# A change to a kernel

A Trainium2 kernel in raw Bass. Each change is traced through the code before it is run; then its result is given, and at the end why.

## The inputs

From the reference program:

~~~python
D_MODEL = 2048
BATCH = 1
SEQ = 256
DEPTH = 1
CHUNK = 64
H_A = 8
DK_A = 128
DV_A = 128
D_A = H_A * DK_A
H_B = 8
DH_B = 128
D_B = H_B * DH_B
N_PAST_CHUNKS = 8
BAND = N_PAST_CHUNKS + 1
REL_FUTURE = CHUNK - 1
REL_PAST = 2 * CHUNK - 1
N_REL = REL_FUTURE + REL_PAST + 1
D_FF = -(-8 * D_MODEL // (3 * 256)) * 256
N_IN = 4 * D_A + 3 * D_B + 2 * D_MODEL
EPS = 1e-6
N_MIXERS = 3
EXPAND = 2
D_INNER = EXPAND * D_MODEL
CHUNK_2 = 128
A_GROUPS = 8
A_GROUP_DIM = D_INNER // A_GROUPS
B_GROUPS = 8
B_GROUP_DIM = D_INNER // B_GROUPS
POOL_WINDOWS = (2, 4, 8, 16)
C_GROUPS = len(POOL_WINDOWS)
C_GROUP_DIM = D_INNER // C_GROUPS
_drawn_inputs = setup_inputs
def setup_inputs(seed=0):
    out = dict(first_inputs(seed))
    for name, value in second_inputs(seed + 1).items():
        if name != "x":
            out[name + "_2"] = value
    return out
def setup_inputs(seed=0):
    import zlib
    import numpy as np
    out = dict(_drawn_inputs(seed))
    spreads = {}
    factors = {'b_gate': 8.0,
     'norm_mix': 5.113,
     'norm_ffn': 15.246,
     'hgrn_lb_logits': 2.679,
     'hgrn_out_gain': 7.382,
     'q_gain': 8.0,
     'k_gain': 8.0,
     'rel_bias': 22.373,
     'a_v_gain_2': 59.624,
     'a_norm_2': 8.0,
     'a_b_s_2': 8.0}
    for name, (base, spread) in spreads.items():
        noise = np.random.default_rng([zlib.crc32(name.encode()), seed]).standard_normal(out[name].shape)
        drawn = base * np.exp(spread * noise) if base else spread * noise
        out[name] = __import__('jax').numpy.asarray(drawn.astype(out[name].dtype))
    for name, factor in factors.items():
        out[name] = (out[name] * factor).astype(out[name].dtype)
    return out
~~~

## The kernel

This version passes the check below. Parts that the changes do not touch are left out, as marked.

~~~python
from contextlib import ExitStack
import concourse.bass as bass
from concourse import mybir
ALU = mybir.AluOpType
ACT = mybir.ActivationFunctionType
F32 = mybir.dt.float32
F32R = mybir.dt.float32r
AX_X = mybir.AxisListType.X
P = 128
T = 256
TB = T // P
D = 2048
DT = D // P
H = 8
DH = 128
DM = H * DH
CHUNK = 64
N_REL = 191
REL_FUTURE = CHUNK - 1
FF = 5632
FT = FF // P
E2 = 4096
ET = E2 // P
G = 8
EPS = 1e-6
NEG = -3.0e38
LN_MIN = 2.0 ** -64
NB = 512
UK = 2
RING = 4
LEVELS = 8
MASKED = 7
EXT = 384
class Segment:
    def __init__(self, weights, form, steps, rows, first, stride, operand):
        self.w, self.form, self.steps, self.units = weights, form, steps, rows // (UK * P)
        self.first, self.stride = first, stride
        self.operand = operand
        self.pair = 2 * self.units
        assert self.pair % RING == 0
class Chain:
    def __init__(self, eng, sem):
        self.eng, self.sem, self.base, self.step, self.at = eng, sem, 0, 0, 0
    def value(self):
        return self.at + self.base if not self.step else self.step[0] * self.step[1] + (self.base + self.at)
    def link(self, instruction):
        instruction.then_inc(self.sem, 1)
        self.at += 1
        self.eng.wait_ge(self.sem, self.value())
    def enter(self, i, per):
        self.base, self.at, self.step = self.base + self.at, 0, (i, per)
    def leave(self, steps):
        assert self.at == self.step[1], (self.at, self.step[1])
        self.base, self.at, self.step = self.base + steps * self.step[1], 0, 0
def build(nc, x, w_in, b_gate, norm_mix, norm_ffn, lb_logits, out_gain, q_gain, k_gain, rel_bias,
# ... lines 56 to 58 left out
    with ctx:
        top = [(nc.sbuf_base + 63) // 64 * 64]
        def at(name, shape, offset, dt=F32):
            return nc.alloc_sbuf_tensor_at(name, [P] + shape, dt, offset=offset)
        def size(shape):
            n = 4
            for s in shape:
                n *= s
            return n
        def new(name, shape, dt=F32):
            offset = top[0]
            top[0] += (size(shape) + 31) // 32 * 32
            return at(name, shape, offset, dt)
        raw = new("raw", [RING, UK, NB])
        w_hi = new("w_hi", [RING, UK, NB], F32R)
        w_lo = new("w_lo", [RING, UK, NB], F32R)
        a_at = top[0]
        a_hi = new("a_hi", [DT, T], F32R)
        a_lo = new("a_lo", [DT, T], F32R)
        x_t = new("x_t", [DT, T])
        x_fin = at("x_fin", [TB, D], a_at)
        gain_fin = at("gain_fin", [D], a_at + size([TB, D]))
        shared = top[0]
        top[0] += 88 * 1024
        KB = 1024
        qf = at("qf", [2 * H, T], shared)
        q_a = qf[:, 0:H]
        f_a = qf[:, H:2 * H]
# ... lines 87 to 111 left out
        wide4 = wide[:].rearrange("p a t -> p (a t)")
# ... lines 113 to 139 left out
        eps_c, gq_c = small[:, 0:1], small[:, 1:2]
        ssx, rx = small[:, 2:4], small[:, 4:6]
        mneg, psum_, rsum = small[:, 6:8], small[:, 8:10], small[:, 10:12]
        rv, rf = small[:, 12:14], small[:, 14:16]
        ssv = small[:, 16:32].rearrange("p (b g) -> p b g", b=TB)
        ssf = small[:, 32:40].rearrange("p (b g) -> p b g", b=TB)
        tot = small[:, 40:42]
        mpos = small[:, 42:44]
# ... lines 148 to 150 left out
        gp = ctx.enter_context(nc.psum_tensor("gp", [P, 2, 2, NB], F32))
        mx = ctx.enter_context(nc.psum_tensor("mx", [P, 4, NB], F32))
        ext = nc.dram_tensor("ext", [H, EXT], F32, kind="Internal").ap()
        hankel = nc.dram_tensor("hankel", [H, P, T], F32, kind="Internal").ap()
        def sem(name):
            return ctx.enter_context(nc.semaphore(name))
# ... lines 157 to 159 left out
        unit_used = sem("unit_used")
# ... lines 161 to 164 left out
        scale_ready = sem("scale_ready")
# ... lines 166 to 186 left out
        sums = sem("sums")
# ... lines 188 to 190 left out
        evac_v = sem("evac_v")
# ... lines 192 to 224 left out
        sv_used = sem("sv_used")
        v_one_in = sem("v_one_in")
        mixer_ready = sem("mixer_ready")
        fin_turned = sem("fin_turned")
        fin_copied = sem("fin_copied")
        gain_in = sem("gain_in")
        out_ready = sem("out_ready")
        out_done = sem("out_done")
        a_op, ff_op, y_op = (a_hi, a_lo), (ff_hi, ff_lo), (y_hi, y_lo)
        ya_op, m_op = (ya_hi, ya_lo), (m_hi, m_lo)
        S = [
            Segment(w_in, "T", 2, D, (0, NB), 2 * NB, a_op),
            Segment(w_in, "N", 2, D, (2 * DM, 2 * DM + NB), 4 * DM, a_op),
# ... lines 238 to 248 left out
        QF, IV, GQK, GATES, PROJ_A, PROJ_B, OUT, FFN_IN, FFN_OUT, V_IN, UG_IN, Y_OUT = range(len(S))
        unit0, block0 = [0], [0]
# ... lines 251 to 253 left out
        OPS = {QF: DT, PROJ_A: H, PROJ_B: H, OUT: DT, FFN_IN: DT, FFN_OUT: FT, V_IN: DT, Y_OUT: ET}
        ALONE = (QF, FFN_IN, FFN_OUT, V_IN, Y_OUT)
# ... lines 256 to 260 left out
        def after(k, i, units):
            return i * S[k].pair + (unit0[k] + units)
        block = ctx.enter_context(nc.Block())
        @block.sync
        def _(sp):
            for b in range(TB):
                sp.dma_start(x_tok[:, b], x[b * P:(b + 1) * P, :]).then_inc(x_in[b], 16)
            def load(k, i):
                s = S[k]
                for j in range(s.pair):
                    if (k, i) != (0, 0) or j >= RING:
                        sp.wait_ge(lo_ready, after(k, i, j + 1 - RING))
                    u = j % s.units
                    c = s.first[j // s.units]
                    src = s.w[u * UK * P:(u + 1) * UK * P, bass.ds(i * s.stride + c, NB)]
                    sp.dma_start(raw[:, j % RING], src.rearrange("(k p) n -> p k n", p=P)).then_inc(
                        raw_in[j % RING], 16)
            load(0, 0)
            with sp.Fori(1, S[0].steps) as i:
                load(0, i)
            for k in range(1, len(S)):
                with sp.Fori(0, S[k].steps) as i:
                    load(k, i)
            sp.wait_ge(unit_used, unit0[Y_OUT])
            sp.dma_start(gain_fin[:], final_norm.partition_broadcast(P)).then_inc(gain_in, 16)
            for b in range(TB):
                sp.wait_ge(out_ready, b + 1)
                sp.dma_start(out[b * P:(b + 1) * P, :], x_fin[:, b]).then_inc(out_done, 16)
            sp.wait_ge(out_done, 16 * TB)
        @block.gpsimd
        def _(pool):
            own = Chain(pool, gp_self)
            own.link(pool.memset(ident[:], 0.0))
            own.link(pool.memset(flip[:], 0.0))
            pool.affine_select(out=ident[:], in_=ident[:], compare_op=ALU.not_equal, fill=1.0, base=0,
# ... lines 296 to 320 left out
            def weigh(h, buf):
                pool.wait_ge(e_ready, h + 1)
                pool.tensor_copy(key_head[buf][:], keys[:, bass.ds(h, 1)].rearrange("p a t -> p (a t)")).then_inc(head_ready, 1)
                for l in range(LEVELS):
                    w = 1 << l
                    two = decay[buf][:, l].rearrange("p (b h j) -> p b h j", h=2, j=w)
                    qh = q_a[:, bass.ds(h, 1)].rearrange("p a (b h j) -> p (a b) h j", h=2, j=w)
                    kh = keys[:, bass.ds(h, 1)].rearrange("p a (b h j) -> p (a b) h j", h=2, j=w)
                    pool.tensor_tensor(two[:, :, 1, :], two[:, :, 1, :], qh[:, :, 1, :], ALU.mult)
                    last = pool.tensor_tensor(two[:, :, 0, :], two[:, :, 0, :], kh[:, :, 0, :], ALU.mult)
                last.then_inc(qk_ready, 1)
            def head_values(h, which):
                pool.wait_ge(pv_done, h + (H * which + 1))
                pool.tensor_copy(v_head[:], val[:, which, :, bass.ds(h * DH, DH)]).then_inc(v_ready, 1)
# ... lines 335 to 356 left out
            pool.dma_start(ws_raw[:], a_w_s.rearrange("g p q -> p g q")).then_inc(ws_in, 16)
            pool.wait_ge(sums, 1)
            pool.dma_start(bs_all[:].rearrange("p g n -> p (g n)"), a_b_s.partition_broadcast(P)).then_inc(bs_in, 16)
            with pool.Fori(0, G) as g:
                pool.wait_ge(sv_done, g + 1)
                pool.tensor_copy(v_one[:], v_g[:, bass.ds(g, 1)].rearrange("p a b n -> p (a b) n")).then_inc(v_one_in, 1)
        @block.scalar
        def _(act):
            own = Chain(act, act_self)
            def split(slot, use, used):
                act.wait_ge(raw_in[slot], use)
                if used is not None:
                    act.wait_ge(unit_used, used)
                act.activation(w_hi[:, slot], raw[:, slot], ACT.Copy).then_inc(hi_ready, 1)
            def step(k, i, evac, last=False, mid=None):
                s = S[k]
                for j in range(s.pair):
                    if not (last and j >= s.pair - RING):
                        n = unit0[k] + RING + j
                        split(j % RING, i * (16 * s.pair // RING) + 16 * (n // RING + 1),
                              after(k, i, j + 1))
                    if j % s.units == s.units - 1:
                        b = j // s.units
                        act.wait_ge(unit_used, after(k, i, j + 1))
                        evac(i, b)
                    if mid is not None:
                        mid(i, j)
            def run(k, evac, per=0, final=False, mid=None, begin=0, end=None):
                steps = (S[k].steps if end is None else end) - final
                if steps - begin == 1 and not final:
                    step(k, begin, evac, mid=mid)
                    return
                with act.Fori(begin, steps) as i:
                    own.enter(i - begin if begin else i, per)
                    step(k, i, evac, mid=mid)
                    own.leave(steps - begin)
                if final:
                    step(k, steps, evac, last=True)
            def none(i, b):
                pass
            act.dma_start(vec_rows[0:DT, 0], norm_mix.rearrange("(r n) -> r n", n=P)).then_inc(gain_mix_in, 16)
            act.wait_ge(x_in[0], 16)
            own.link(act.activation(wide4, x_tok[:, 0], ACT.Square, accum_out=ssx[:, 0:1]))
            act.wait_ge(vec_ready, 1)
            for g in range(8):
                act.wait_ge(turned, g + 1)
                for m in (2 * g, 2 * g + 1):
                    act.activation(a_hi[:, m], mx[:, g % 4, (m % 2) * T:(m % 2 + 1) * T], ACT.Copy, scale=col(GAIN_MIX + m))
                act.activation(x_t[:, 2 * g:2 * g + 2].rearrange("p m t -> p (m t)"), mx[:, g % 4], ACT.Copy).then_inc(
                    turned_out, 1)
                if g % 2:
# ... lines 408 to 411 left out
            act.sem_inc(exp_done, 1)
            def rms(dst, src, dim):
                return act.activation(dst, src, ACT.Sqrt, scale=1.0 / dim, bias=eps_c[0:dst.shape[0]])
            def x_root(i, j):
                if j == 1:
                    own.link(act.activation(wide4, x_tok[:, 1], ACT.Square, accum_out=ssx[:, 1:2]))
                if j == 2:
                    rms(rx, ssx, D).then_inc(x_rooted, 1)
            run(QF, none, mid=x_root, end=1)
            run(QF, none, begin=1)
            act.wait_ge(x_inverse, 1)
            def copied(k):
                for b in range(2):
                    act.wait_ge(bank_free[b], 1 + block0[k + 1] // 2)
            def decay_exp(h, buf):
                act.wait_ge(z_ready, h + 1)
                act.activation(decay[buf][:], decay[buf][:], ACT.Exp).then_inc(e_ready, 1)
            def hgrn_first(i, j):
                if j == 0:
                    copied(QF)
                    act.activation(wide[:], q_a, ACT.Sigmoid).then_inc(sig_ready, 1)
                if j == 1:
                    act.activation(f_a, f_a, ACT.Sigmoid).then_inc(sig_ready, 1)
                if j == 4:
                    act.wait_ge(pre_ready, 1)
                    act.activation(f_a, f_a, ACT.Ln).then_inc(ln_ready, 1)
                if j == 11:
                    decay_exp(0, 0)
            def val_out(i, b):
                for t in range(TB):
                    ins = act.activation(val[:, bass.ds(i, 1), t, b * NB:(b + 1) * NB].rearrange("p a n -> p (a n)"), gp[:, b, t],
                                         ACT.Copy, scale=rx[:, t:t + 1])
                ins.then_inc(bank_free[b], 1)
            run(IV, val_out, mid=hgrn_first, end=1)
            run(IV, val_out, begin=1)
            def cross_copy(h):
                act.wait_ge(prod_done, h * 3 + 4)
                act.wait_ge(pv_done, h + 1)
                act.activation(p_t[:, P:2 * P], mx[:, 3, 0:P], ACT.Copy).then_inc(cross_copied, 1)
            def hgrn(i, j):
                h, u, b = i * 2 + j // 8, j % 8, j // 8
                if u == 2 and not (isinstance(i, int) and b == 1):
                    decay_exp(h + 1, 1 - b)
                if u == 5:
                    cross_copy(h)
                if u == 7:
                    act.wait_ge(pv_done, h + 2)
                    act.activation(q_a[:, bass.ds(h, 1)].rearrange("p a t -> p (a t)"), mx[:, 3, T:2 * T], ACT.Copy).then_inc(o_copied, 1)
            run(GQK, none, mid=hgrn)
            def gate_sigmoid(i, tile0):
                for m in range(4):
                    one = gates[:, bass.ds(tile0 + m, 1)]
                    ins = act.activation(one, one, ACT.Sigmoid, bias=vec[:, 0, bass.ds(tile0 + (B_GATE + m), 1)])
                ins.then_inc(gates_ready, 1)
            def gates_before(i, half):
                act.wait_ge(bank_free[half], i + (block0[GATES] // 2 + 1))
                gate_sigmoid(i, i * 8 + (4 * half - 8))
            def squares(r):
                if r:
                    act.wait_ge(ms_done, r)
                act.activation(wide[:], (q_a, q_b, k_b)[r], ACT.Square).then_inc(sq_ready, 1)
            def hgrn_end(i, j):
                hgrn(i + 3, j)
                if j == 15:
                    copied(GQK)
                    act.wait_ge(o_copied, H + 1)
                    squares(0)
# ... lines 479 to 492 left out
            def attention(i, j):
# ... lines 494 to 501 left out
                if u == 2:
                    act.wait_ge(pt_done, h + 1)
                    act.activation(p_t[:], mx[:, 1, 0:3 * P], ACT.Copy).then_inc(pt_copied, 1)
                if u == 3:
                    act.wait_ge(pv_done, h + (H + 2))
                    act.activation(g_a[:, 1, bass.ds(h, 1)].rearrange("p a t -> p (a t)"), mx[:, 3, T:2 * T], ACT.Copy).then_inc(o_copied, 1)
            run(GATES, none, mid=hgrn_end, end=1)
            run(GATES, none, mid=norms, begin=1, end=2)
            run(GATES, none, mid=attention, begin=2)
            act.wait_ge(unit_used, unit0[PROJ_A])
            act.wait_ge(o_copied, 2 * H + 1)
            for c in range(2):
                act.activation(a_hi[:, 4 * c:4 * c + 4], q_b[:, 4 * c:4 * c + 4], ACT.Copy).then_inc(op_hi, 4)
            def last_gates(i, j):
                if j == 2:
                    for b in range(2):
                        act.wait_ge(bank_free[b], block0[GATES] // 2 + 1 + S[GATES].steps)
                    gate_sigmoid(i, i * 4 + (2 * DT - 8))
            run(PROJ_A, none, mid=last_gates)
            def merged(i, b):
                act.wait_ge(evac_v, i * 2 + (b + 1))
                act.activation(m_hi[:, bass.ds(i * 8 + 4 * b, 4)], gates[:, bass.ds(i * 8 + 4 * b, 4)], ACT.Copy).then_inc(op_hi, 4)
            run(PROJ_B, merged)
            def residual(r):
                def evac(i, b):
                    act.wait_ge(evac_v, i * 2 + (5 + 4 * r + b))
                    act.activation(wide[:, 0:4], x_t[:, bass.ds(i * 8 + 4 * b, 4)], ACT.Square).then_inc(sq_ready, 1)
                return evac
            def norm_root(i, j):
                if j == 2:
                    act.wait_ge(ms_done, 4)
                    rms(rstd[:, 0], mx[:, 2, 0:T], D).then_inc(rstd_ready, 1)
            run(OUT, residual(0))
            def ffn(i, b):
                if b == 0:
                    act.wait_ge(bank_free[0], i + (block0[FFN_IN] // 2 + 2))
                    act.activation(wide[:, 0:4], wide[:, 0:4], ACT.Silu).then_inc(gated, 1)
            run(FFN_IN, ffn, mid=norm_root, end=1)
            run(FFN_IN, ffn, begin=1)
            run(FFN_OUT, residual(1))
            def v_first(i, j):
                if j == 2:
                    act.wait_ge(ms_done, 6)
                    rms(rstd[:, 0], mx[:, 2, 0:T], D).then_inc(rstd_ready, 1)
                    rms(r_tok, mx[:, 3, 0:TB], D).then_inc(rstd_ready, 1)
                if j == 6:
                    act.wait_ge(scale_ready, 1)
            def v_out(i, b):
                for t in range(TB):
                    dst = v_g[:, bass.ds(i * 2 + b, 1), t].rearrange("p a n -> p (a n)")
                    own.link(act.activation(dst, gp[:, b, t], ACT.Gelu_apprx_tanh, scale=r_tok[:, t:t + 1]))
                for t in range(TB):
                    dst = v_g[:, bass.ds(i * 2 + b, 1), t].rearrange("p a n -> p (a n)")
                    ins = act.activation(wide4[:, t * NB:(t + 1) * NB], dst, ACT.Square,
                                         accum_out=ssv[:, t, bass.ds(i * 2 + b, 1)])
                own.link(ins)
                act.sem_inc(bank_free[b], 1)
# ... lines 559 to 563 left out
            def ug(i, b):
                if b == 0:
                    act.wait_ge(bank_free[0], i + (block0[UG_IN] // 2 + 2))
                    act.activation(u_act[:], u_act[:], ACT.Gelu_apprx_tanh).then_inc(gated, 1)
                else:
                    act.wait_ge(bank_free[1], i + (block0[UG_IN] // 2 + 2))
                    act.activation(g_act[:], g_act[:], ACT.Silu).then_inc(gated, 1)
            run(UG_IN, ug)
            def x_turned(i, j):
                g = j - 1
                if 0 <= g < 8:
                    act.wait_ge(fin_turned, g + 1)
                    b, c = g // 4, g % 4
                    act.activation(x_fin[:, b, c * NB:(c + 1) * NB], mx[:, g % 4], ACT.Copy).then_inc(fin_copied, 1)
            def fin(i, b):
                for t in range(TB):
                    if t == 0:
                        act.wait_ge(evac_v, i * 2 + (13 + b))
                    own.link(act.activation(wide4[:, 0:NB], x_fin[:, t, bass.ds(i * 2 * NB + b * NB, NB)], ACT.Square,
                                            accum_out=ssf[:, t, bass.ds(i * 2 + b, 1)]))
            run(Y_OUT, fin, per=4, final=True, mid=x_turned)
            act.sem_inc(sums, 1)
            act.wait_ge(sums2, 2)
            rms(rf, tot, D).then_inc(rstd_ready, 1)
        @block.vector
        def _(dve):
            own = Chain(dve, dve_self)
            def split(slot, n):
                dve.wait_ge(hi_ready, n)
                dve.tensor_tensor(w_lo[:, slot], raw[:, slot], w_hi[:, slot], ALU.subtract).then_inc(lo_ready, 1)
            def step(k, i, evac, last=False, mid=None):
                s = S[k]
                for j in range(s.pair):
                    if not (last and j >= s.pair - RING):
                        split(j % RING, after(k, i, RING + j + 1))
                    if j % s.units == s.units - 1:
                        b = j // s.units
                        dve.wait_ge(unit_used, after(k, i, j + 1))
                        evac(i, b)
                    if mid is not None:
                        mid(i, j)
            def run(k, evac, per=0, final=False, mid=None, begin=0, end=None):
                steps = (S[k].steps if end is None else end) - final
                if steps - begin == 1 and not final:
                    step(k, begin, evac, mid=mid)
                    return
                with dve.Fori(begin, steps) as i:
                    own.enter(i - begin if begin else i, per)
                    step(k, i, evac, mid=mid)
                    own.leave(steps - begin)
                if final:
                    step(k, steps, evac, last=True)
            def none(i, b):
                pass
            dve.memset(small[:, 0:1], EPS)
            dve.memset(gp[:, 0, 0, 0:1], 0.0).then_inc(bank_free[0], 1)
            dve.memset(gp[:, 1, 0, 0:1], 0.0).then_inc(bank_free[1], 1)
            dve.memset(ones[:], 1.0)
            own.link(dve.memset(pick, 0.0))
            dve.memset(pick[:, H - 1:H], 1.0)
            dve.wait_ge(vec_t, 1)
            dve.tensor_copy(vec[:, 0, 0:DT], gp[:, 1, 0, 0:DT]).then_inc(vec_ready, 1)
            dve.wait_ge(vec_ready, 1)
            for g in range(8):
# ... lines 628 to 636 left out
            e = REL_FUTURE + 1 + N_REL
            dve.tensor_copy(ext_sb[:, e:EXT], ext_sb[:, e - 1:e].broadcast_to([H, EXT - e])).then_inc(ext_made, 1)
            dve.wait_ge(vec_t, 2)
            dve.tensor_copy(vec[:, 0, DT:ROWS0], gp[:, 1, 0, DT:ROWS0])
# ... lines 641 to 652 left out
            dve.sem_inc(p_ready, 1)
            dve.sem_inc(sv_used, 1)
            def scaled(dst, b, factors=rstd):
                dve.tensor_tensor(dst, gp[:, b].rearrange("p a (c t) -> p (a c) t", c=2), factors[:].broadcast_to([P, 4, T]),
                                  ALU.mult).then_inc(bank_free[b], 1)
            def x_inverse_(i, j):
                if j == 3:
                    dve.wait_ge(x_rooted, 1)
                    own.link(dve.reciprocal(rx, rx))
                    for b in range(TB):
                        ins = dve.tensor_scalar(scan[:, b * P:(b + 1) * P], ident[:], rx[:, b:b + 1], None, ALU.mult)
                    ins.then_inc(x_inverse, 1)
                if j == 5:
                    dve.wait_ge(x_spread, 1)
                    own.link(dve.tensor_copy(r_x[:, 0], mx[:, 2, 0:T]))
            def qf_out(i, b):
                scaled(qf[:, bass.ds(i * 8 + 4 * b, 4)], b, r_x)
            run(QF, qf_out, mid=x_inverse_, end=1)
            run(QF, qf_out, begin=1)
            def decays(h, buf, part_):
# ... lines 673 to 685 left out
                if part_ == 1:
# ... lines 687 to 690 left out
                    own.link(dve.tensor_scalar(z[:, 0:c1], scan[:, 0:c1], scan[:, c1 - 1:c1], -1.0, ALU.subtract, ALU.mult))
                    dve.tensor_scalar(z[:, 0:c1], z[:, 0:c1], scan[:, c2 - 1:c2], None, ALU.add).then_inc(z_ready, 1)
            def sums_within(h):
                lf = f_a[:, bass.ds(h, 1)].rearrange("p a t -> p (a t)")
                for c in range(T // CHUNK):
                    c0, c1 = c * CHUNK, (c + 1) * CHUNK
                    ins = dve.tensor_tensor_scan(scan[:, c0:c1], ones[:, 0:CHUNK], lf[:, c0:c1], 0.0, ALU.mult, ALU.add)
                own.link(ins)
            def scores(h, b):
                dve.wait_ge(prod_done, h * 3 + (b + 2))
                dve.wait_ge(pv_done, h + 1)
                part8 = mx[:, 0:2].rearrange("p a n -> p (a n)")
                own.link(dve.tensor_tensor(masked[:].rearrange("p l t -> p (l t)"), part8[:, 0:MASKED * P],
                                           masks[:].rearrange("p l t -> p (l t)"), ALU.mult))
                dst = p_t[:, 2 * b * P:(2 * b + 1) * P]
                own.link(dve.tensor_reduce(dst, masked[:].rearrange("p l t -> p t l"), AX_X, ALU.add))
                dve.tensor_tensor(dst[0:CHUNK, CHUNK:P], dst[0:CHUNK, CHUNK:P],
                                  part8[0:CHUNK, MASKED * P:MASKED * P + CHUNK], ALU.add).then_inc(p_ready, 1)
# ... lines 709 to 727 left out
            def hgrn(i, j):
                h, u, b = i * 2 + j // 8, j % 8, j // 8
                if u in (0, 1) and not (isinstance(i, int) and b == 1):
                    if u == 0:
                        dve.wait_ge(prod_done, h * 3 + 1)
                    decays(h + 1, 1 - b, u)
                if u in (2, 5):
                    scores(h, u // 5)
            def gqk_out(i, b):
                scaled(g_a[:, bass.ds(i, 1), 4 * b:4 * b + 4].rearrange("p a c t -> p (a c) t"), b, r_x)
            run(GQK, gqk_out, per=12, mid=hgrn)
            def hgrn_end(i, j):
                hgrn(i + 3, j)
# ... lines 741 to 780 left out
            def gate_out(i, b):
                scaled(gates[:, bass.ds(i * 8 + 4 * b, 4)], b, r_x)
# ... lines 783 to 789 left out
            def proj_a(i, b):
                g4 = gates[:, bass.ds(i * 8 + 4 * b, 4)].rearrange("p (a c) t -> p a (c t)", a=2)
                dve.tensor_tensor(g4, gp[:, b], g4, ALU.mult).then_inc(bank_free[b], 1)
            def proj_b(i, b):
                ga = gates[:, bass.ds(i * 8 + 4 * b, 4)].rearrange("p (a c) t -> p a (c t)", a=2)
                gb = gates[:, bass.ds(i * 8 + (DT + 4 * b), 4)].rearrange("p (a c) t -> p a (c t)", a=2)
                own.link(dve.tensor_tensor(gb, gp[:, b], gb, ALU.mult))
                dve.sem_inc(bank_free[b], 1)
                own.link(dve.tensor_tensor(ga, ga, gb, ALU.add))
                dve.sem_inc(evac_v, 1)
                dve.wait_ge(op_hi, i * 8 + (hi0[OUT] + 4 * b + 4))
                four = bass.ds(i * 8 + 4 * b, 4)
                dve.tensor_tensor(m_lo[:, four], gates[:, four], m_hi[:, four].bitcast(F32), ALU.subtract).then_inc(op_ready, 4)
            dve.wait_ge(gates_ready, 2 * S[GATES].steps - 2)
            run(PROJ_A, proj_a)
            dve.wait_ge(gates_ready, 2 * S[GATES].steps)
            run(PROJ_B, proj_b, per=4)
            def residual(r, gain):
                def evac(i, b):
                    x4 = x_t[:, bass.ds(i * 8 + 4 * b, 4)].rearrange("p (a c) t -> p a (c t)", a=2)
                    own.link(dve.tensor_tensor(x4, gp[:, b], x4, ALU.add))
                    dve.sem_inc(evac_v, 1)
                    dve.sem_inc(bank_free[b], 1)
                    for m in range(4):
                        one = bass.ds(i * 8 + (4 * b + m), 1)
                        ins = dve.tensor_scalar(a_hi[:, one], x_t[:, one], vec[:, 0, bass.ds(i * 8 + (gain + 4 * b + m), 1)],
                                                None, ALU.mult)
                    own.link(ins)
                    for m in range(4):
                        one = bass.ds(i * 8 + (4 * b + m), 1)
                        ins = dve.scalar_tensor_tensor(out=a_lo[:, one], in0=x_t[:, one],
                                                       scalar=vec[:, 0, bass.ds(i * 8 + (gain + 4 * b + m), 1)],
                                                       in1=a_hi[:, one].bitcast(F32), op0=ALU.mult, op1=ALU.subtract)
                    ins.then_inc(op_ready, 4)
                    dve.wait_ge(sq_ready, i * 2 + (4 + 4 * r + b))
                    own.link(dve.tensor_reduce(part[:], wide[:, 0:4].rearrange("p m t -> p t m"), AX_X, ALU.add))
                    own.link(dve.tensor_tensor(total[:], total[:], part[:], ALU.add))
                return evac
            own.link(dve.memset(total[:], 0.0))
            run(OUT, residual(0, GAIN_FFN), per=8)
            dve.sem_inc(norm_part, 1)
            def norm_inverse(i, j):
                if j == 2:
                    dve.wait_ge(rstd_ready, 4)
                    own.link(dve.reciprocal(rstd[:], rstd[:]))
            def ffn(i, b):
                if b == 0:
                    scaled(wide[:, 0:4], 0)
                    return
                scaled(wide[:, 4:8], 1)
                dve.wait_ge(bank_free[1], i + (block0[FFN_IN] // 2 + 2))
                dve.wait_ge(gated, i + 1)
                own.link(dve.tensor_tensor(wide[:, 4:8], wide[:, 4:8], wide[:, 0:4], ALU.mult))
                own.link(dve.tensor_copy(ff_hi[:, bass.ds(i * 4, 4)], wide[:, 4:8]))
                dve.tensor_tensor(ff_lo[:, bass.ds(i * 4, 4)], wide[:, 4:8], ff_hi[:, bass.ds(i * 4, 4)].bitcast(F32),
                                  ALU.subtract).then_inc(op_ready, 4)
            run(FFN_IN, ffn, mid=norm_inverse, end=1)
            run(FFN_IN, ffn, per=2, begin=1)
            own.link(dve.memset(total[:], 0.0))
            run(FFN_OUT, residual(1, GAIN_A), per=8)
            dve.sem_inc(norm_part, 1)
            def v_first(i, j):
                if j == 2:
                    dve.wait_ge(rstd_ready, 6)
                    own.link(dve.reciprocal(rstd[:], rstd[:]))
                    dve.reciprocal(r_tok, r_tok).then_inc(scale_ready, 1)
            run(V_IN, none, mid=v_first, end=1)
            run(V_IN, none, begin=1)
            dve.wait_ge(sums, 1)
            own.link(dve.tensor_reduce(tot, ssv, AX_X, ALU.add))
            dve.sem_inc(sums2, 1)
# ... lines 861 to 868 left out
            def ug(i, b):
                if b == 0:
# ... lines 871 to 879 left out
                    dve.sem_inc(sv_used, 1)
                    dve.wait_ge(gated, i * 2 + (S[FFN_IN].steps + 1))
                    own.link(dve.tensor_tensor(y_one[:], y_one[:], u_act[:], ALU.mult))
                else:
                    scaled(g_act[:], 1)
                    dve.wait_ge(gated, i * 2 + (S[FFN_IN].steps + 2))
                    own.link(dve.tensor_tensor(y_one[:], y_one[:], g_act[:], ALU.mult))
                    own.link(dve.tensor_copy(y_hi[:, bass.ds(i * 4, 4)], y_one[:]))
                    dve.tensor_tensor(y_lo[:, bass.ds(i * 4, 4)], y_one[:], y_hi[:, bass.ds(i * 4, 4)].bitcast(F32),
                                      ALU.subtract).then_inc(op_ready, 4)
            run(UG_IN, ug, per=4)
            def fin(i, b):
                if not isinstance(i, int) and b == 0:
                    dve.wait_ge(fin_copied, 8)
                xf = x_fin[:, :, bass.ds(i * 2 * NB + b * NB, NB)]
                own.link(dve.tensor_tensor(xf, gp[:, b], xf, ALU.add))
                dve.sem_inc(evac_v, 1)
                dve.sem_inc(bank_free[b], 1)
            run(Y_OUT, fin, per=2, final=True)
            dve.wait_ge(sums, 2)
            own.link(dve.tensor_reduce(tot, ssf, AX_X, ALU.add))
            dve.sem_inc(sums2, 1)
            dve.wait_ge(rstd_ready, 8)
            own.link(dve.reciprocal(rf, rf))
            dve.wait_ge(gain_in, 16)
            for b in range(TB):
                dve.scalar_tensor_tensor(out=x_fin[:, b], in0=x_fin[:, b], scalar=rf[:, b:b + 1], in1=gain_fin[:],
                                         op0=ALU.mult, op1=ALU.mult).then_inc(out_ready, 1)
        @block.tensor
        def _(pe):
            def unit(k, i, j):
                s = S[k]
                hi, lo = s.operand
                b, u, slot = j // s.units, j % s.units, j % RING
                pe.wait_ge(lo_ready, after(k, i, j + 1))
                for kk in range(UK):
                    t = u * UK + kk
                    first = u == 0 and kk == 0
                    last = u == s.units - 1 and kk == UK - 1
                    for m in range(4 if s.form == "T" else 2):
                        for p, (wp, ap) in enumerate(((w_hi, hi), (w_hi, lo), (w_lo, hi))):
                            if s.form == "T":
                                out_ = gp[:, b, m // 2, (m % 2) * T:(m % 2 + 1) * T]
                                stat, mov = wp[:, slot, kk, m * P:(m + 1) * P], ap[:, t, :]
                                start = first and m % 2 == 0 and p == 0
                            else:
                                out_ = gp[:, b, m, :]
                                stat, mov = ap[:, t, m * P:(m + 1) * P], wp[:, slot, kk, :]
                                start = first and p == 0
                            ins = pe.matmul(out_, stat, mov, start=start, stop=last and p == 2, skip_group_check=True)
                ins.then_inc(unit_used, 1)
            def step(k, i, mid):
                s = S[k]
                for j in range(s.pair):
                    if j % s.units == 0:
                        b = j // s.units
                        pe.wait_ge(bank_free[b], i + (block0[k] // 2 + 1))
                    if k in OPS:
                        pe.wait_ge(op_ready, op0[k] + (j % s.units + 1) * UK)
                    unit(k, i, j)
                    if mid is not None:
                        mid(i, j)
            def run(k, mid=None, begin=0, end=None):
                end = S[k].steps if end is None else end
                if end - begin == 1:
                    step(k, begin, mid)
                    return
                with pe.Fori(begin, end) as i:
                    step(k, i, mid)
            pe.wait_ge(consts, 2)
            pe.wait_ge(bank_free[1], 1)
            pe.wait_ge(gain_mix_in, 16)
            pe.transpose(gp[:, 1, 0, 0:DT], vec_rows[0:DT, 0], ident[0:DT, 0:DT]).then_inc(vec_t, 1)
            for g in range(8):
                if g >= 4:
# ... lines 955 to 963 left out
            pe.wait_ge(vec_ready, 1)
            pe.transpose(gp[:, 1, 0, 0:ROWS0], vec_rows[0:ROWS0, 0], ident[0:ROWS0, 0:ROWS0])
            pe.transpose(gp[:, 1, 1, 0:ROWS1], vec_rows[0:ROWS1, 1], ident[0:ROWS1, 0:ROWS1]).then_inc(vec_t, 1)
            for credit in (prod_done, pv_done, s_done, sv_done):
                pe.sem_inc(credit, 1)
            def x_spread_(i, j):
                if j == 4:
                    pe.wait_ge(x_inverse, 1)
                    pe.matmul(mx[:, 2, 0:T], ones[:], scan[:], start=True, stop=True, skip_group_check=True).then_inc(x_spread, 1)
                if j == 6:
                    pe.wait_ge(vec_ready, 2)
            run(QF, mid=x_spread_, end=1)
            run(QF, begin=1)
            run(IV)
            def level_products(h, b, buf):
# ... lines 979 to 989 left out
                pe.matmul(part8[0:CHUNK, MASKED * P:MASKED * P + CHUNK], decay[buf][:, LEVELS - 2, c0:c0 + CHUNK],
                          decay[buf][:, LEVELS - 2, c0 + CHUNK:c0 + P], start=True, stop=True,
                          skip_group_check=True).then_inc(prod_done, 1)
            def values(h):
                pe.wait_ge(v_ready, h + 1)
                pe.wait_ge(o_copied, h + 1)
                pe.matmul(mx[:, 3, T:2 * T], v_head[:, 0], p_t[:, 0:T], start=True, stop=False, skip_group_check=True)
                pe.matmul(mx[:, 3, T + P:2 * T], v_head[:, 1], p_t[:, T:3 * P], start=False, stop=True,
                          skip_group_check=True).then_inc(pv_done, 1)
# ... lines 999 to 1012 left out
            def hgrn_end(i, j):
                hgrn(i + 3, j)
# ... lines 1015 to 1030 left out
            def attention(i, j):
                h, u = (i - 2) * 4 + j // 4, j % 4
                if u == 0:
# ... lines 1034 to 1044 left out
                    pe.matmul(s_[:, P:3 * P], q_head[:, P:T], kh, start=False, stop=True,
                              skip_group_check=True).then_inc(s_done, 1)
                if u == 2:
                    pe.wait_ge(pn_ready, h + 1)
# ... lines 1049 to 1058 left out
            run(PROJ_B)
            run(OUT)
            def norm_sum(r):
                pe.wait_ge(norm_part, r + 1)
                pe.matmul(mx[:, 2, 0:T], ones[:], total[:], start=True, stop=True, skip_group_check=True).then_inc(ms_done, 1)
            def norm_ffn_sum(i, j):
                if j == 1:
                    norm_sum(0)
            run(FFN_IN, mid=norm_ffn_sum, end=1)
            run(FFN_IN, begin=1)
            run(FFN_OUT)
            def v_first(i, j):
                if j == 1:
                    norm_sum(1)
                    for t in range(TB):
                        ins = pe.matmul(mx[:, 3, t:t + 1], total[:, t * P:(t + 1) * P], ones[:, 0:1], start=True,
                                        stop=True, skip_group_check=True)
                    ins.then_inc(ms_done, 1)
                if j == 6:
                    pe.wait_ge(ws_in, 16)
                    for g in range(G):
                        ins = pe.transpose(mx[:, g // 4, (g % 4) * P:(g % 4 + 1) * P], ws_raw[:, g], ident[:])
                    ins.then_inc(ws_turned, 1)
# ... lines 1082 to 1097 left out
            def x_turn(i, j):
                g = j - 1
                if not 0 <= g < 8:
                    return
                if g == 0:
                    pe.wait_ge(sv_used, G + 1)
                if g >= 4:
                    pe.wait_ge(fin_copied, g - 3)
                b, c = g // 4, g % 4
                for m in range(4):
                    ins = pe.transpose(mx[:, g % 4, m * P:(m + 1) * P], x_t[:, 4 * c + m, b * P:(b + 1) * P], ident[:])
                ins.then_inc(fin_turned, 1)
            run(Y_OUT, mid=x_turn, end=1)
            run(Y_OUT, begin=1)
def kernel(**inputs):
# ... lines 1113 to 1117 left out
    def given(name):
        a = np.ascontiguousarray(inputs[name])
        arrays[name + "_in"] = a
        return nc.dram_tensor(name + "_in", a.shape, F32, kind="ExternalInput").ap()
    one = lambda name: given(name)[0]
    out = nc.dram_tensor("result", [1, T, D], F32, kind="ExternalOutput").ap()
# ... lines 1124 to 1131 left out
~~~

## The check

Each version is built for the chip and then run in the instruction-level simulator with its race detector on. The run must end, and the outputs must be finite and agree with the reference within bounds. A version can fail by a data race, a semaphore race, a deadlock, NaN or inf, wrong values, a read of memory that it has not written, or a refusal by the build. The simulator fills memory that was never written with NaN and refuses most reads of bytes that still belong to an earlier tile.

## Change 1, to the kernel above

~~~diff
--- before.py
+++ after.py
@@ -77,7 +77,7 @@
         a_lo = new("a_lo", [DT, T], F32R)
         x_t = new("x_t", [DT, T])
         x_fin = at("x_fin", [TB, D], a_at)
-        gain_fin = at("gain_fin", [D], a_at + size([TB, D]))
+        gain_fin = at("gain_fin", [1, D], a_at + size([TB, D]))
         shared = top[0]
         top[0] += 88 * 1024
         KB = 1024
@@ -228,7 +228,9 @@
         fin_turned = sem("fin_turned")
         fin_copied = sem("fin_copied")
         gain_in = sem("gain_in")
-        out_ready = sem("out_ready")
+        fin_squared = sem("fin_squared")
+        rows_a = sem("rows_a")
+        rows_v = sem("rows_v")
         out_done = sem("out_done")
         a_op, ff_op, y_op = (a_hi, a_lo), (ff_hi, ff_lo), (y_hi, y_lo)
         ya_op, m_op = (ya_hi, ya_lo), (m_hi, m_lo)
@@ -282,11 +284,13 @@
                 with sp.Fori(0, S[k].steps) as i:
                     load(k, i)
             sp.wait_ge(unit_used, unit0[Y_OUT])
-            sp.dma_start(gain_fin[:], final_norm.partition_broadcast(P)).then_inc(gain_in, 16)
-            for b in range(TB):
-                sp.wait_ge(out_ready, b + 1)
-                sp.dma_start(out[b * P:(b + 1) * P, :], x_fin[:, b]).then_inc(out_done, 16)
-            sp.wait_ge(out_done, 16 * TB)
+            sp.dma_start(gain_fin[:, 0], final_norm.partition_broadcast(P)).then_inc(gain_in, 16)
+            for c in range(2):
+                half = slice(c * D // 2, (c + 1) * D // 2)
+                for b, rows in ((1, rows_v), (0, rows_a)):
+                    sp.wait_ge(rows, c + 1)
+                    sp.dma_start(out[b * P:(b + 1) * P, half], x_fin[:, b, half]).then_inc(out_done, 16)
+            sp.wait_ge(out_done, 16 * 2 * TB)
         @block.gpsimd
         def _(pool):
             own = Chain(pool, gp_self)
@@ -383,15 +387,15 @@
                         mid(i, j)
             def run(k, evac, per=0, final=False, mid=None, begin=0, end=None):
                 steps = (S[k].steps if end is None else end) - final
-                if steps - begin == 1 and not final:
+                if steps - begin == 1:
                     step(k, begin, evac, mid=mid)
-                    return
-                with act.Fori(begin, steps) as i:
-                    own.enter(i - begin if begin else i, per)
-                    step(k, i, evac, mid=mid)
-                    own.leave(steps - begin)
+                else:
+                    with act.Fori(begin, steps) as i:
+                        own.enter(i - begin if begin else i, per)
+                        step(k, i, evac, mid=mid)
+                        own.leave(steps - begin)
                 if final:
-                    step(k, steps, evac, last=True)
+                    step(k, steps, evac, last=True, mid=mid)
             def none(i, b):
                 pass
             act.dma_start(vec_rows[0:DT, 0], norm_mix.rearrange("(r n) -> r n", n=P)).then_inc(gain_mix_in, 16)
@@ -415,7 +419,7 @@
             def x_root(i, j):
                 if j == 1:
                     own.link(act.activation(wide4, x_tok[:, 1], ACT.Square, accum_out=ssx[:, 1:2]))
-                if j == 2:
+                if j == 3:
                     rms(rx, ssx, D).then_inc(x_rooted, 1)
             run(QF, none, mid=x_root, end=1)
             run(QF, none, begin=1)
@@ -528,7 +532,7 @@
                     act.activation(wide[:, 0:4], x_t[:, bass.ds(i * 8 + 4 * b, 4)], ACT.Square).then_inc(sq_ready, 1)
                 return evac
             def norm_root(i, j):
-                if j == 2:
+                if j == 4:
                     act.wait_ge(ms_done, 4)
                     rms(rstd[:, 0], mx[:, 2, 0:T], D).then_inc(rstd_ready, 1)
             run(OUT, residual(0))
@@ -540,7 +544,7 @@
             run(FFN_IN, ffn, begin=1)
             run(FFN_OUT, residual(1))
             def v_first(i, j):
-                if j == 2:
+                if j == 4:
                     act.wait_ge(ms_done, 6)
                     rms(rstd[:, 0], mx[:, 2, 0:T], D).then_inc(rstd_ready, 1)
                     rms(r_tok, mx[:, 3, 0:TB], D).then_inc(rstd_ready, 1)
@@ -571,20 +575,26 @@
             run(UG_IN, ug)
             def x_turned(i, j):
                 g = j - 1
-                if 0 <= g < 8:
+                if i == 0 and 0 <= g < 8:
                     act.wait_ge(fin_turned, g + 1)
                     b, c = g // 4, g % 4
                     act.activation(x_fin[:, b, c * NB:(c + 1) * NB], mx[:, g % 4], ACT.Copy).then_inc(fin_copied, 1)
+                if (i, j) == (1, 20):
+                    act.activation(mpos[:, 0:1], eps_c, ACT.Sqrt)
             def fin(i, b):
                 for t in range(TB):
-                    if t == 0:
-                        act.wait_ge(evac_v, i * 2 + (13 + b))
-                    own.link(act.activation(wide4[:, 0:NB], x_fin[:, t, bass.ds(i * 2 * NB + b * NB, NB)], ACT.Square,
-                                            accum_out=ssf[:, t, bass.ds(i * 2 + b, 1)]))
-            run(Y_OUT, fin, per=4, final=True, mid=x_turned)
-            act.sem_inc(sums, 1)
+                    act.wait_ge(evac_v, 13 + 2 * (2 * i + b) + t)
+                    ins = act.activation(wide4[:, t * NB:(t + 1) * NB], x_fin[:, t, (2 * i + b) * NB:(2 * i + b + 1) * NB],
+                                         ACT.Square, accum_out=ssf[:, t, 2 * i + b:2 * i + b + 1])
+                own.link(ins)
+                act.sem_inc(fin_squared, 1)
+            run(Y_OUT, fin, final=True, mid=x_turned)
             act.wait_ge(sums2, 2)
             rms(rf, tot, D).then_inc(rstd_ready, 1)
+            act.wait_ge(scale_ready, 2)
+            for c in range(2):
+                half = x_fin[:, 0, c * D // 2:(c + 1) * D // 2]
+                act.activation(half, half, ACT.Copy, scale=rf[:, 0:1]).then_inc(rows_a, 1)
         @block.vector
         def _(dve):
             own = Chain(dve, dve_self)
@@ -604,15 +614,15 @@
                         mid(i, j)
             def run(k, evac, per=0, final=False, mid=None, begin=0, end=None):
                 steps = (S[k].steps if end is None else end) - final
-                if steps - begin == 1 and not final:
+                if steps - begin == 1:
                     step(k, begin, evac, mid=mid)
-                    return
-                with dve.Fori(begin, steps) as i:
-                    own.enter(i - begin if begin else i, per)
-                    step(k, i, evac, mid=mid)
-                    own.leave(steps - begin)
+                else:
+                    with dve.Fori(begin, steps) as i:
+                        own.enter(i - begin if begin else i, per)
+                        step(k, i, evac, mid=mid)
+                        own.leave(steps - begin)
                 if final:
-                    step(k, steps, evac, last=True)
+                    step(k, steps, evac, last=True, mid=mid)
             def none(i, b):
                 pass
             dve.memset(small[:, 0:1], EPS)
@@ -656,13 +666,13 @@
                 dve.tensor_tensor(dst, gp[:, b].rearrange("p a (c t) -> p (a c) t", c=2), factors[:].broadcast_to([P, 4, T]),
                                   ALU.mult).then_inc(bank_free[b], 1)
             def x_inverse_(i, j):
-                if j == 3:
+                if j == 4:
                     dve.wait_ge(x_rooted, 1)
                     own.link(dve.reciprocal(rx, rx))
                     for b in range(TB):
                         ins = dve.tensor_scalar(scan[:, b * P:(b + 1) * P], ident[:], rx[:, b:b + 1], None, ALU.mult)
                     ins.then_inc(x_inverse, 1)
-                if j == 5:
+                if j == 6:
                     dve.wait_ge(x_spread, 1)
                     own.link(dve.tensor_copy(r_x[:, 0], mx[:, 2, 0:T]))
             def qf_out(i, b):
@@ -829,7 +839,7 @@
             run(OUT, residual(0, GAIN_FFN), per=8)
             dve.sem_inc(norm_part, 1)
             def norm_inverse(i, j):
-                if j == 2:
+                if j == 5:
                     dve.wait_ge(rstd_ready, 4)
                     own.link(dve.reciprocal(rstd[:], rstd[:]))
             def ffn(i, b):
@@ -849,7 +859,7 @@
             run(FFN_OUT, residual(1, GAIN_A), per=8)
             dve.sem_inc(norm_part, 1)
             def v_first(i, j):
-                if j == 2:
+                if j == 5:
                     dve.wait_ge(rstd_ready, 6)
                     own.link(dve.reciprocal(rstd[:], rstd[:]))
                     dve.reciprocal(r_tok, r_tok).then_inc(scale_ready, 1)
@@ -889,22 +899,34 @@
                                       ALU.subtract).then_inc(op_ready, 4)
             run(UG_IN, ug, per=4)
             def fin(i, b):
-                if not isinstance(i, int) and b == 0:
+                if (i, b) == (0, 0):
                     dve.wait_ge(fin_copied, 8)
-                xf = x_fin[:, :, bass.ds(i * 2 * NB + b * NB, NB)]
-                own.link(dve.tensor_tensor(xf, gp[:, b], xf, ALU.add))
-                dve.sem_inc(evac_v, 1)
+                for t in range(TB):
+                    xf = x_fin[:, t, (2 * i + b) * NB:(2 * i + b + 1) * NB]
+                    own.link(dve.tensor_tensor(xf, gp[:, b, t], xf, ALU.add))
+                    dve.sem_inc(evac_v, 1)
                 dve.sem_inc(bank_free[b], 1)
-            run(Y_OUT, fin, per=2, final=True)
-            dve.wait_ge(sums, 2)
+            def times_gain(n):
+                dve.wait_ge(fin_squared, n + 1)
+                cols = slice(n * NB, (n + 1) * NB)
+                return dve.tensor_tensor(x_fin[:, :, cols], x_fin[:, :, cols], gain_fin[:, :, cols].broadcast_to([P, TB, NB]), ALU.mult)
+            def fin_gain(i, j):
+                if (i, j) == (0, 24):
+                    dve.wait_ge(gain_in, 16)
+                    times_gain(0)
+                if i == 1 and j in (8, 24):
+                    times_gain(j // 16 + 1)
+            run(Y_OUT, fin, final=True, mid=fin_gain)
+            dve.wait_ge(fin_squared, 4)
             own.link(dve.tensor_reduce(tot, ssf, AX_X, ALU.add))
             dve.sem_inc(sums2, 1)
+            own.link(times_gain(3))
             dve.wait_ge(rstd_ready, 8)
             own.link(dve.reciprocal(rf, rf))
-            dve.wait_ge(gain_in, 16)
-            for b in range(TB):
-                dve.scalar_tensor_tensor(out=x_fin[:, b], in0=x_fin[:, b], scalar=rf[:, b:b + 1], in1=gain_fin[:],
-                                         op0=ALU.mult, op1=ALU.mult).then_inc(out_ready, 1)
+            dve.sem_inc(scale_ready, 1)
+            for c in range(2):
+                half = x_fin[:, 1, c * D // 2:(c + 1) * D // 2]
+                dve.tensor_scalar(half, half, rf[:, 1:2], None, ALU.mult).then_inc(rows_v, 1)
         @block.tensor
         def _(pe):
             def unit(k, i, j):
@@ -967,7 +989,7 @@
             for credit in (prod_done, pv_done, s_done, sv_done):
                 pe.sem_inc(credit, 1)
             def x_spread_(i, j):
-                if j == 4:
+                if j == 5:
                     pe.wait_ge(x_inverse, 1)
                     pe.matmul(mx[:, 2, 0:T], ones[:], scan[:], start=True, stop=True, skip_group_check=True).then_inc(x_spread, 1)
                 if j == 6:
@@ -1062,13 +1084,13 @@
                 pe.wait_ge(norm_part, r + 1)
                 pe.matmul(mx[:, 2, 0:T], ones[:], total[:], start=True, stop=True, skip_group_check=True).then_inc(ms_done, 1)
             def norm_ffn_sum(i, j):
-                if j == 1:
+                if j == 3:
                     norm_sum(0)
             run(FFN_IN, mid=norm_ffn_sum, end=1)
             run(FFN_IN, begin=1)
             run(FFN_OUT)
             def v_first(i, j):
-                if j == 1:
+                if j == 3:
                     norm_sum(1)
                     for t in range(TB):
                         ins = pe.matmul(mx[:, 3, t:t + 1], total[:, t * P:(t + 1) * P], ones[:, 0:1], start=True,
~~~

### Trace

1. The diff in order.
- `gain_fin` becomes shape [1, D] per partition, at the same offset `a_at + size([TB, D])`.
- New semaphores `fin_squared`, `rows_a`, `rows_v`; `out_ready` is gone.
- SP: gain DMA into `gain_fin[:, 0]`, then four half-row output DMAs and a final wait of 64 on `out_done`.
- ACT and DVE `run`: a single step is unrolled even with `final`, and `mid` reaches the last step.
- QF timing: `x_root` moves from 2 to 3, `x_inverse_` from 3 to 4 and 5 to 6, `x_spread_` from 4 to 5.
- FFN_IN and V_IN timing: PE goes from 1 to 3, ACT from 2 to 4, DVE from 2 to 5.
- ACT `x_turned` gets an `i == 0` guard and a Sqrt into `mpos[:, 0:1]`. `fin` now works per t on `evac_v`, and the tail scales x_fin token block 0.
- DVE `fin` works per t. New `times_gain`/`fin_gain` wait on `gain_in` and `fin_squared`; the tail scales block 1 and increments `scale_ready`.

2. Space and shapes. a_hi takes 16·256·4 = 16384 bytes and a_lo the same. x_fin takes 2·2048·4 = 16384 and gain_fin takes 8192 inside a_lo. Nothing grows. `gain_fin[:, 0]` is [P, D], which matches the broadcast source. `gain_fin[:, :, cols]` is [P, 1, 512] broadcast to [P, 2, 512], against x_fin[:, :, cols] of [P, 2, 512]. All are fp32 in SBUF, legal for VectorE.

3. QF timing. Could the shifted mids starve each other? ACT at j=3 needs unit_used for 4 units, then runs the root. DVE at j=4 waits x_rooted and gives x_inverse. PE after unit 5 waits x_inverse; unit 5 needed lo_ready 6, and DVE at j=4 has already given 9. DVE at j=6 needs hi_ready from ACT's split, which needs PE unit 6. That unit comes after the x_spread matmul, so `dve.wait_ge(x_spread, 1)` is met. With 8 units per block, r_x is ready before `qf_out` at j=7.

4. FFN_IN and V_IN timing. PE issues the norm sum after unit 3, ACT waits ms_done at j=4, and DVE waits rstd_ready at j=5, before the evacuation at j=7. ACT's split at j=4 waits for unit 4, which PE issues after the sum. In V_IN ACT waits `scale_ready` 1 at j=6, after DVE's j=5. No wait points backwards.

5. The `run` change. Columns 0..2047 in blocks of 2·NB = 1024 give Y_OUT 2 steps. With `final`, steps = 1, so step 0 and then step 1 run with integer i. Rows 4096 give 16 units per block and a pair of 32. Chain values stay `at + base` with no loop, so removing `per` is consistent.

6. `evac_v` counts. PROJ_B, OUT and FFN_OUT add 4 each, so 12. DVE now adds one per t: block n, t gives 13 + 2n + t. ACT waits `13 + 2 * (2 * i + b) + t`: 13, 14 at n=0 and 19, 20 at n=3. They match. The ACT accumulator writes are closed by `own.link(ins)` on the second activation of the FIFO engine before `fin_squared` rises.

7. `fin_gain` at (0, 24): `dve.wait_ge(gain_in, 16)`, now inside the Y_OUT step. Question: is the gain DMA issued by then? The only printed increment is on SP: `sp.dma_start(gain_fin[:, 0], ...).then_inc(gain_in, 16)`. In SP program order it stands after `for k in range(1, len(S))`, which includes both steps of Y_OUT, because Y_OUT is the last index in `range(len(S))`.

8. What those loads need: `sp.wait_ge(lo_ready, after(k, i, j + 1 - RING))`. Let U be unit0[Y_OUT].
- i=0, j=0 needs U − 3.
- i=0, j=31 needs U + 28.
- i=1, j=0 needs U + 32 − 3 = U + 29.
- i=1, j=1 needs U + 30.
- i=1, j=31 needs U + 60.

So SP issues the gain DMA only after lo_ready has reached U + 60.

9. What DVE has given at (0, 24). `split(j % RING, after(k, i, RING + j + 1))` at j=24 handles unit count U + 29 and increments lo_ready once. The count n on hi_ready is also the split's own ordinal, confirmed by PE's `pe.wait_ge(lo_ready, after(k, i, j + 1))` for unit j. Hence lo_ready is U + 29 when `mid` is called. DVE then blocks on gain_in, and its next split, at j=25, lies behind that wait.

10. Following SP: it issues load (1, 0) at U + 29, then waits at (1, 1) for U + 30. Only DVE's split raises lo_ready in the printed code, and DVE is stopped. SP therefore never reaches the gain DMA, gain_in stays 0 and DVE never resumes. Could another engine load the gain? `gain_mix_in` is a different semaphore and the GpSimd DMAs printed use `ws_in` and `bs_in`. The previous code waited on gain_in only after all of Y_OUT's splits, so SP could finish its loads first. The cycle is closed in the new code.

11. PE and ACT at that point. PE can run the units up to index 28 of step 0, then waits lo_ready for unit 29. ACT proceeds until unit_used stops. Neither raises lo_ready or gain_in, so neither breaks the cycle.

12. Remaining places. `times_gain(0)` needs fin_squared 1, given by ACT at j=15, before any starvation. `scale_ready` 2 comes after the linked reciprocal, so both halves of the tail read a finished rf. `sums` keeps its value of 1 for the waits that remain. `rows_a` and `rows_v` reach 2 each, and four DMAs make 64. The Sqrt into mpos reads eps_c, written by the DVE memset at the start; mpos's earlier use is in partly left-out lines (attention) and is not guessed at. None of the tail runs before step 10.

13. Weighing. The timing shifts, the counts and the shapes close. The wait on gain_in at (0, 24) depends on a DMA placed behind loads that need 31 further DVE splits. This does not depend on schedule. The expected result is a hang, with DVE on gain_in and SP on lo_ready.

Verdict before the run: it deadlocks (chance of passing: 3 in 100).

### Result

The version deadlocked.

~~~text
DeadlockException: Deadlock detected!
simulate(): machine quiescent with 29 timeline(s) still parked — deadlock:
  core 0 I-14469: parked on SemWait { wait: SyncWait { sync_type: semaphore, id: 105, ant_name: Some("lo_ready"), wait_mode: sem_ge_imm, wait_value: Some(726), wait_reg: None }, receive_overhead_ns: 29 }
  core 0 I-14973: parked on SemWait { wait: SyncWait { sync_type: semaphore, id: 96, ant_name: Some("barrier_Pool_Activation_PE_DVE_SP_gather"), wait_mode: sem_ge_imm, wait_value: Some(4), wait_reg: None }, receive_overhead_ns: 8 }
  core 0 I-15159: parked on SemWait { wait: SyncWait { sync_type: semaphore, id: 105, ant_name: Some("lo_ready"), wait_mode: sem_ge_reg, wait_value: None, wait_reg: Some("SP_tmp_1661") }, receive_overhead_ns: 0 }
  core 0 I-4374: parked on SemWait { wait: SyncWait { sync_type: semaphore, id: 101, ant_name: Some("raw_in1"), wait_mode: sem_ge_imm, wait_value: Some(2928), wait_reg: None }, receive_overhead_ns:
~~~

## Trying a fix

Steps 7 to 10 found it. With U = 696, `lo_ready` 726 is unit U + 29, and `raw_in1` 2928 is use 183, load (1, 1). The message is cut before any `gain_in` line. The gain DMA must follow step 0's loads, before step 1's.

~~~diff
--- before.py
+++ after.py
@@ -281,9 +281,11 @@
             with sp.Fori(1, S[0].steps) as i:
                 load(0, i)
-            for k in range(1, len(S)):
+            for k in range(1, Y_OUT):
                 with sp.Fori(0, S[k].steps) as i:
                     load(k, i)
+            load(Y_OUT, 0)
             sp.wait_ge(unit_used, unit0[Y_OUT])
             sp.dma_start(gain_fin[:, 0], final_norm.partition_broadcast(P)).then_inc(gain_in, 16)
+            load(Y_OUT, 1)
             for c in range(2):
                 half = slice(c * D // 2, (c + 1) * D // 2)
~~~

The last load of step 0 needs `lo_ready` U + 28, and DVE has given U + 29 when it waits on `gain_in`, so the DMA is issued. The wait on `unit_used` still keeps it behind the last reads of `a_lo`. The load counts stay as they were, with integer indices as in `load(0, 0)`. The risk is a fault in the tail or in `mpos`, which the deadlock hid; the printed counts there close. Chance of passing: 88 in 100.

The patched version passed the check.

The run confirms that the cycle is gone and that the tail it hid passes; the patched version was not run on a chip. The patch cures the fault and gives up none of the change. "must follow step 0's loads, before step 1's" is too narrow: load (1, 0) needs only U + 29, already given, and Pool's queue could issue the DMA after its last loop, behind the same wait on `unit_used`.

## Why change 1 failed

The rule comes from in-order issue: an engine may not wait for a DMA that its queue starts only after increments the same engine makes behind that wait. Before the change, the wait stood after DVE's last split, which protected these lines. A chip would hang as well: the hang page of the Trainium skill names unsatisfiable semaphore waits as a cause.

The trace in hindsight. The forecast was right, by the real cause. Steps 7 to 10 decided it.

One step is false. Step 11 says "ACT proceeds until unit_used stops". ACT's split tests `raw_in[slot]` first, and at j=29 of step 0 it needs load (1, 1), which SP never issued; the message's `raw_in1` wait fits that. Step 11's place for PE, waiting for unit 29, fits the message.

Step 5's two steps and 16 units per block rest on the left-out Y_OUT segment; the message's numbers fit them. The fix's claim that no unit from U on reads `a_lo` rests on that segment's operand, which is left out as well. Step 12's tail was not reached in the failing version. The patched version keeps that tail, so its counts hold in the simulator. The trace named no second fault, and the run showed none.

To carry over. When a wait on a DMA is moved earlier, find where the issuing queue starts that DMA and check whether any wait ahead of it there needs, directly or through another engine, an increment that the waiting engine makes only after its own wait.
